# A change to a kernel

A Trainium2 kernel in raw Bass. Each change is traced through the code before it is run; then its result is given, and at the end why.

## The inputs

From the reference program:

~~~python
D_MODEL = 1024
BATCH = 1
SEQ = 256
DEPTH = 2
CHUNK = 64
Q_BLOCK = 128
RMS_EPS = 1e-6
FOX_HEADS = 4
FOX_HEAD_DIM = 64
DSA_HEADS = 4
DSA_HEAD_DIM = 64
DSA_KV_RANK = 128
IDX_HEADS = 8
IDX_HEAD_DIM = 32
IDX_TOPK = 256
RWKV_HEADS = 8
RWKV_HEAD_DIM = 64
RWKV_W_LORA = 64
RWKV_A_LORA = 64
RWKV_V_LORA = 32
RWKV_G_LORA = 128
RWKV_LN_EPS = 64e-5
FOX_W = FOX_HEADS * FOX_HEAD_DIM
DSA_W = DSA_HEADS * DSA_HEAD_DIM
RWKV_W = RWKV_HEADS * RWKV_HEAD_DIM
N_BRANCH = 3
GATE_W = N_BRANCH * D_MODEL
D_FF_DENSE = 2816
N_EXPERTS = 8
TOP_K_EXPERTS = 2
D_FF_EXPERT = 3584
FOX_COLS = (FOX_W, FOX_W, FOX_W, FOX_HEADS)
DSA_COLS = (DSA_W, DSA_KV_RANK, IDX_HEADS * IDX_HEAD_DIM, IDX_HEAD_DIM, IDX_HEADS)
RWKV_COLS = (RWKV_W, RWKV_W, RWKV_W, RWKV_W_LORA, RWKV_A_LORA, RWKV_G_LORA)
FOX_IN = sum(FOX_COLS)
DSA_IN = sum(DSA_COLS)
RWKV_IN = sum(RWKV_COLS)
D_IN = FOX_IN + DSA_IN + RWKV_IN + GATE_W
kernel_name = "hybrid_fox_dsa_rwkv7_moe_trunk"
~~~

The reference program's inputs, by name, type and shape:

~~~text
x: float32 [1, 256, 1024]
w_in: float32 [2, 1024, 6316]
b_gate: float32 [2, 3072]
g_mix: float32 [2, 1024]
fox_f_bias: float32 [2, 4]
dsa_kv_norm: float32 [2, 128]
dsa_w_uk: float32 [2, 4, 64, 128]
dsa_w_uv: float32 [2, 4, 128, 64]
rwkv_mu: float32 [2, 1792]
rwkv_w0: float32 [2, 512]
rwkv_w_up: float32 [2, 64, 512]
rwkv_a0: float32 [2, 512]
rwkv_a_up: float32 [2, 64, 512]
rwkv_g_up: float32 [2, 128, 512]
rwkv_k_k: float32 [2, 512]
rwkv_k_a: float32 [2, 512]
rwkv_r_k: float32 [2, 8, 64]
rwkv_ln_g: float32 [2, 512]
rwkv_ln_b: float32 [2, 512]
vres_down: float32 [1, 1024, 32]
vres_mu: float32 [1, 32]
vres_up: float32 [1, 32, 512]
vres_v0: float32 [1, 512]
p_fox: float32 [2, 256, 1024]
p_dsa: float32 [2, 256, 1024]
p_rwkv: float32 [2, 512, 1024]
w_out: float32 [2, 1024, 1024]
g_ffn: float32 [2, 1024]
ffn_w_gate: float32 [1, 1024, 2816]
ffn_w_up: float32 [1, 1024, 2816]
ffn_w_down: float32 [1, 2816, 1024]
router_w: float32 [1, 1024, 8]
router_b: float32 [1, 8]
moe_w_gate: float32 [1, 8, 1024, 3584]
moe_w_up: float32 [1, 8, 1024, 3584]
moe_w_down: float32 [1, 8, 3584, 1024]
g_final: float32 [1024]
~~~

## The kernel

This version passes the check below. Parts that the changes do not touch are left out, as marked.

~~~python
from contextlib import ExitStack
import concourse.bass as bass
from concourse import mybir
F32 = mybir.dt.float32
I32 = mybir.dt.int32
ALU = mybir.AluOpType
ACT = mybir.ActivationFunctionType
AX = mybir.AxisListType.X
PE_ENGINE = mybir.EngineType.PE
P = 128
D = 1024
KD = D // P
T = 256
NT = T // P
# ... lines 15 to 31 left out
NE = 8
FFE = 3584
NIT = 10
NPOS = 2 * NIT
LN_EPS = 64e-5
DECAY = 0.6065306597126334
NEG = -1e30
SLOT = KD * 512
CAP = 96
SCAP = 64
NG = CAP // 32
GROUPS = (NG, SCAP // 32)
NSLOT = sum(GROUPS)
NMAIN = NE // 2
# ... lines 46 to 52 stand in the diff
    with ctx:
        base = (nc.sbuf_base + 63) // 64 * 64
        end = nc.sbuf_usable_end
        cursor = [base]
        def place(name, shape, at=None, dt=F32):
# ... lines 58 to 60 left out
            if at is None:
                at = cursor[0]
                cursor[0] = (at + n + 31) // 32 * 32
            assert at + n <= end, (name, at + n, end)
            return nc.alloc_sbuf_tensor_at(name, shape, dt, offset=at)
        def overlay(at, limit, items):
            made = {}
            for name, shape in items:
# ... lines 69 to 75 left out
        ident = place("ident", [P, P])
# ... lines 77 to 88 left out
        iota = place("iota", [P, P])
        tab = place("tab", [1, NPOS + 2], dt=I32)
# ... lines 91 to 122 left out
        sq = place("sq", [P, KD, T])
        ring0 = cursor[0]
        NS, NSE = 3, 8
        slots = [place(f"slot{i}", [P, SLOT], ring0 + i * SLOT * 4) for i in range(NSE)]
# ... lines 127 to 152 left out
        aa, kk, kp, bb = (R2[n] for n in ("aa", "kk", "kp", "bb"))
# ... lines 154 to 186 left out
        xt = place("xt", [P, NT, D], r1)
# ... lines 188 to 190 left out
        E = overlay(moe0, end, [("ht", [P, NT, D]), ("xg", [P, NG, KD, 32]), ("Ys", [P, NG, 256]),
# ... lines 192 to 200 left out
        (ht, xg, Ys, SpT, Sl, Sp, lg, mr, sl, eqr, csr, nr, gt, ex, pos) = (E[n] for n in (
            "ht", "xg", "Ys", "SpT", "Sl", "Sp", "lg", "mr", "sl", "eqr", "csr", "nr", "gt", "ex", "pos"))
# ... lines 203 to 205 left out
        (tot, ekey, rank, small, place2, over, extra, cb, first, capx, count) = (E[n] for n in (
            "tot", "ekey", "rank", "small", "place2", "over", "extra", "cb", "first", "capx", "count"))
        eid, base, posI, gateI = (E[n] for n in ("eid", "base", "posI", "gateI"))
        F = overlay(lora0, lora1, [("gs", [P, NG, 512]), ("av", [P, NG, 512])])
        gs, av = F["gs"], F["av"]
        aT = place("aT", [P, NG, 16, 32], sq0)
        banks = [ctx.enter_context(nc.psum_tensor(f"bank{i}", [P, 512], F32)) for i in range(8)]
        def sem(name):
            return ctx.enter_context(nc.semaphore(name))
        S = {n: sem(n) for n in (
            "consts", "rows_in", "gmix_in", "gmix", "tok_std", "tok_inv", "diag", "x_in", "smallw_in", "vecs", "sq_ready", "std_ready", "h_ready",
            "x_ready", "squares", "added", "fox_z", "fox_e", "fox_l", "fox_F", "max_ready", "exp_ready", "p_ready",
            "css", "cstd", "cn_ready", "sel_ready", "shift_ready", "k_ready", "tanh_ready", "masks", "amasks", "w_zero",
            "cum_ready", "ksq", "kinv", "kk_ready", "rk_ready", "exps_ready", "ar_ready", "ginv",
            "v_ready", "lo_ready", "t_first", "ti_ready", "t_copied", "x_copied", "gn_ready", "gsq", "gstd", "o_ready", "merged",
# ... lines 221 to 226 left out
        slot_full = [sem(f"slot_full{i}") for i in range(NSE)]
        bank_full = [sem(f"bank_full{i}") for i in range(8)]
        bank_done = [sem(f"bank_done{i}") for i in range(8)]
        def need(eng, name, value):
            assert value > 0
            eng.wait_ge(S[name], value)
        def stepper(eng, name):
            n = [0]
            def step(ins):
                ins.then_inc(S[name], 1)
                n[0] += 1
# ... lines 238 to 266 left out
        loads = [0] * NSE
        load_at = {}
        def open_slot(pe, name):
# ... lines 270 to 273 left out
            pe.wait_ge(slot_full[s], 16 * loads[s])
# ... lines 275 to 279 left out
        def ring_at(n):
            return (n + NS) % NSE
        w_in = a["w_in"]
        def c3(t, k, n):
            return t[:, 0:k * n].rearrange("p (k n) -> p k n", k=k)
        def v2(bank):
            return bank[:, :].rearrange("p (m t) -> p m t", m=2)
# ... lines 287 to 294 left out
        def _(pe):
# ... lines 296 to 322 left out
            def token_sums(b, src, ks, first, last):
                for k in ks:
                    for tt in range(NT):
                        ins = mm(b[:, tt:tt + 1], src[:, k, tt * P:(tt + 1) * P], ones[:, 0:1],
                                 start=first and k == ks[0] and tt == 0, stop=last and k == ks[-1],
                                 skip_group_check=True)
# ... lines 329 to 364 left out
            for l in range(DEPTH):
# ... lines 366 to 475 left out
                half = {}
# ... lines 477 to 658 left out
                def filler():
                    nm, src, off, g, j = fill.pop(0)
                    n = f"{l}{nm}{g}"
                    if nm == "pd" and g == 0 and j == 0:
                        pe.wait_ge(slot_full[load_at[L + "pa"][0]], 16 * load_at[L + "pa"][1])
# ... lines 664 to 691 left out
                for c in range(NC):
# ... lines 693 to 712 left out
                    if c < NC - 1:
# ... lines 714 to 720 left out
                        for j in range(4):
                            for u in range(2):
                                ins = mm(bz[hs(u), j * HD:(j + 1) * HD], bt[hs(q), tt, head(u, j)],
                                         SA[hs(q), tt, col(u, j)], start=False, stop=j == 3,
                                         skip_group_check=True)
# ... lines 726 to 842 left out
                if l == 0:
# ... lines 844 to 849 left out
                    def dense(i, nf, first, last):
                        sl3 = [(sturn[0] + s) % NS for s in range(3)]
                        for s, name in enumerate(("gate", "up")):
                            si = sl3[s]
                            pe.wait_ge(slot_full[si], 16 * (loads[si] + 1) + i * 16)
# ... lines 855 to 866 left out
                        si = sl3[2]
                        pe.wait_ge(slot_full[si], 16 * (loads[si] + 1) + i * 16)
                        w = c3(slots[si], nf, D)
                        for g in range(nf // 2):
                            pe.wait_ge(bank_done[2 + g], fills[2 + g] + i + 1)
                            for m in range(KD):
                                for k in range(2 * g, 2 * g + 2):
                                    ins = mm(v2(banks[4 + m // 2])[:, m % 2, :], w[:, k, m * P:(m + 1) * P],
                                             hid[:, k, :], start=first and k == 0, stop=last and k == nf - 1,
                                             skip_group_check=True)
# ... lines 877 to 879 left out
                    for bi in range(4, 8):
                        mm(banks[bi][:, 0:1], cst[:, 0:1].broadcast_to([P, P]), cst[:, 0:1],
                           start=True, stop=False, skip_group_check=True).then_inc(bank_full[bi], 1)
# ... lines 883 to 902 left out
            loop_fill["e"] = (list(fills), list(loads))
            for bi in range(8):
                pe.wait_ge(bank_done[bi], fills[bi])
            def strip(t, p):
                return t.rearrange("r (b q c) -> r q b c", q=4, c=32)[:, p]
            def gather(ng):
                for g in range(ng):
                    for tt in range(NT):
                        for p in range(4):
                            ins = mm(banks[g][32 * p:32 * p + 32, 0:256].rearrange("s (b c) -> s b c", c=32),
                                     Sl[:, tt, 32 * g:32 * g + 32], strip(ht[:, tt, :], p),
                                     start=tt == 0, stop=tt == NT - 1)
                    ins.then_inc(S["xg_full"], 1)
            def scatter(ng):
                for j in range(2):
                    for g in range(ng):
                        for p in range(4):
                            ins = mm(v2(banks[SCAT[p]])[:, j, :], Ys[32 * p:32 * p + 32, g, j * P:(j + 1) * P],
# ... lines 921 to 1004 stand in the diff
                            ins = nc.tensor.transpose(o[:, tt * P:(tt + 1) * P],
# ... lines 1006 to 1038 stand in the diff
        def _(sp):
            def vec(tile, row, ap):
                n = ap.shape[0]
                sp.dma_start(rows[row:row + n, tile, :], ap).then_inc(S["rows_in"], 16)
            def lk(ap):
                return ap.rearrange("l (k p) -> (l k) p", p=P)
            sp.dma_start(xt[:, :, :], a["x"][0].rearrange("(t p) d -> p t d", p=P)).then_inc(S["x_in"], 16)
            sp.dma_start(rows[0:16, 0, :], lk(a["g_mix"])).then_inc(S["gmix_in"], 16)
            def load(name, width, views):
# ... lines 1048 to 1051 left out
                for i, (dst, src) in enumerate(views(slots[s])):
                    assert i == 0
                    sp.dma_start(dst, src).then_inc(slot_full[s], 16)
# ... lines 1055 to 1077 left out
            for l in range(DEPTH):
                L = f"{l}"
                load(L + "w0", 512, columns(l, FOX0, 512))
                if l == 0:
# ... lines 1082 to 1094 left out
                    sp.dma_start(b_rt[:, :], a["router_b"].broadcast_to([P, NE])).then_inc(S["rows_in"], 16)
# ... lines 1096 to 1101 left out
                sp.dma_start(w[:, :, 0:260], wv[:, :, FOX0 + 512:FOX0 + 772]).then_inc(slot_full[s], 16)
# ... lines 1103 to 1121 left out
                sp.dma_start(w[:, 2:4, :], a["p_dsa"][l].rearrange("(k p) n -> p k n", p=P)).then_inc(slot_full[s], 16)
                def paced(name, part, k, src, after):
# ... lines 1124 to 1128 left out
                    for i in range(4):
# ... lines 1130 to 1134 left out
                        else:
                            ins.then_inc(slot_full[s], 16)
# ... lines 1137 to 1143 left out
                if l == 0:
# ... lines 1145 to 1149 left out
                    for si, t_, src in ((0, c3(slots[sl3[0]], KD, 512), wg[:, :, 0:512]),
# ... lines 1151 to 1154 left out
                        sp.dma_start(t_, src).then_inc(slot_full[sl3[si]], 16)
                    with sp.Fori(1, DI) as i:
# ... lines 1157 to 1159 left out
                        sp.dma_start(c3(slots[sl3[0]], KD, 512), srcs[0]).then_inc(slot_full[sl3[0]], 16)
                        sp.wait_ge(bank_full[3], fl[3] + i)
                        sp.dma_start(c3(slots[sl3[1]], KD, 512), srcs[1]).then_inc(slot_full[sl3[1]], 16)
                        sp.wait_ge(S["down_done"], i)
                        sp.dma_start(c3(slots[sl3[2]], 4, D), srcs[2]).then_inc(slot_full[sl3[2]], 16)
                    c0 = DI * 512
                    sp.wait_ge(bank_full[1], fl[1] + DI)
                    sp.dma_start(c3(slots[sl3[0]], KD, 256), wg[:, :, c0:FF]).then_inc(slot_full[sl3[0]], 16)
                    sp.wait_ge(bank_full[3], fl[3] + DI)
                    sp.dma_start(c3(slots[sl3[1]], KD, 256), wu[:, :, c0:FF]).then_inc(slot_full[sl3[1]], 16)
                    sp.wait_ge(S["down_done"], DI)
                    sp.dma_start(c3(slots[sl3[2]], 2, D), wd[:, c0 // P:FF // P, :]).then_inc(slot_full[sl3[2]], 16)
# ... lines 1172 to 1177 left out
            def expert(e, free):
                n = 0
                for t_, half in ((mg, 0), (mu, 0), (mg, 1), (md, 0), (mu, 1), (md, 1)):
                    c0, width = HALVES[half]
                    nb_ = width // P
                    for q in range(4):
# ... lines 1184 to 1191 left out
                        sp.dma_start(dst, src.rearrange("o p k n -> (o p) k n")).then_inc(slot_full[ring_at(n)], 16)
                        n += 1
            need(sp, "merged", 8)
            def first_free(n):
# ... lines 1196 to 1198 left out
                if n >= NSE:
                    sp.wait_ge(S["slots_used"], n - NSE + 1)
            expert(0, first_free)
            sp.wait_ge(S["tab_ready"], 2)
            rest = sp.value_load(tab[0:1, NPOS + 1:NPOS + 2], min_val=1, max_val=NPOS - 1)
            with sp.Fori(0, rest) as i:
                e = sp.value_load(tab[0:1, bass.ds(i + 1, 1)], min_val=0, max_val=NE - 1)
                def free(n):
                    sp.wait_ge(S["slots_used"], i * NLOAD + (NLOAD + n - NSE + 1))
                expert(e, free)
            sp.dma_start(grow[:, :], a["g_final"].rearrange("(o d) -> o d", o=1).broadcast_to([P, D])).then_inc(S["g_row"], 16)
            for tt in range(NT):
                sp.wait_ge(S["out_tok"], 4 * tt + 4)
                sp.dma_start(out[0, tt * P:(tt + 1) * P, :], xt[:, tt, :]).then_inc(S["stored"], 16)
            sp.wait_ge(S["stored"], 16 * NT)
        @block.gpsimd
        def _(gp):
            count, sync = stepper(gp, "pool_step")
            def step(ins):
                count(ins)
                sync()
# ... lines 1220 to 1290 left out
            for l in range(DEPTH):
# ... lines 1292 to 1300 left out
                for lev in range(1, NLEV - 1):
                    for tt in range(NT):
# ... lines 1303 to 1308 left out
                        nc.gpsimd.tensor_tensor(Lo[:, tt, :, :], Bm[:, tt, :, :, 0, :].rearrange("p u j t -> p (u j) t"),
                                                level[:, lev:lev + 1, :].broadcast_to([P, 8, HC]),
                                                ALU.mult).then_inc(S["lo_ready"], 1)
                    if lev == 1:
                        need(gp, "lo_ready", l * (NLEV - 2) * NT + NT)
                        for q in range(2):
                            nc.gpsimd.memset(Tf[64 * q + 32:64 * q + 64, :, :, 0:32], 0.0).then_inc(S["t_copied"], 1)
                        need(gp, "t_copied", 6 * l + 2)
                need_sb(gp, f"{l}z{NLEV - 2}")
                need(gp, "lo_ready", (l + 1) * (NLEV - 2) * NT)
# ... lines 1319 to 1322 left out
                o = nsqs[l]
                for g in range(1, 3):
                    need(gp, "squares", 4 * (2 * l + 1) + g + 1)
                    if g > 1:
                        need(gp, "added", 2 * l + 1)
# ... lines 1328 to 1336 stand in the diff
            step, sync = stepper(act, "scalar_step")
            need(act, "consts", 1)
            def copy(o, i, scale=1.0):
                return A(o, i, ACT.Copy, scale=scale)
            def evac(name, o, sel=lambda b: b[:, :], scale=1.0):
                b = take(act, name)
                done(copy(o, sel(b), scale), name)
            def norm_sq(n, dst, x_part):
                for g in range(4):
                    x_part(g)
                    A(dst[:, 2 * g:2 * g + 2, :], x[:, 2 * g:2 * g + 2, :], ACT.Square,
                      scale=1 / 32).then_inc(S["squares"], 1)
# ... lines 1349 to 1362 left out
            def exps(n, l):
                for part, buf in enumerate((L0, L1b)):
                    need(act, "max_ready", 2 * n + part + 1)
                    for hh in range(4):
                        A(buf[:, hh, :], buf[:, hh, :], ACT.Exp, bias=st[:, 2 * (n % 2) + part, 1, hh:hh + 1],
                          scale=0.125, accum_out=st[:, 2 * (n % 2) + part, 2, hh:hh + 1]
                          ).then_inc(S["exp_ready"], 1)
            for l in range(DEPTH):
# ... lines 1371 to 1389 left out
                A(ccs[:, :], b[:, 0:T], ACT.Square, scale=KV ** -0.5).then_inc(S["css"], 1)
# ... lines 1391 to 1397 left out
                A(ft[:, :], ft[:, :], ACT.Exp, scale=-1.0).then_inc(S["fox_e"], 1)
# ... lines 1399 to 1475 left out
                A(em[:, :, :].rearrange("p j (c t) -> p j c t", c=NC), cumc[:, :, :, 1:], ACT.Exp,
                  scale=DECAY).then_inc(S["exps_ready"], 1)
# ... lines 1478 to 1508 left out
                for g in range(2):
                    need_sb(act, f"{l}gm{g}")
                    A(ysq[:, 2 * g:2 * g + 2, :], ym[:, 2 * g:2 * g + 2, :], ACT.Square, scale=0.125).then_inc(S["gsq"], 1)
# ... lines 1512 to 1520 left out
                if l == 0:
                    norm_std(2 * l + 1)
                    fl, _, _ = loop_fill["d"]
                    def silu(i, nf):
                        for g in range(nf // 2):
                            act.wait_ge(bank_full[g], i + (fl[g] + 1))
                            act.wait_ge(bank_done[2 + g], i + fl[2 + g])
                            A(hsig[:, 2 * g:2 * g + 2, :], v2(banks[g]), ACT.Silu).then_inc(bank_done[g], 1)
                    with act.Fori(0, DI) as i:
                        silu(i, 4)
                    silu(DI, 2)
            b = take(act, "rt")
            A(rst[:, :], b[:, 2 * NE:2 * NE + NT], ACT.Sqrt, bias=cst[:, 1:2]).then_inc(S["std_tok"], 1)
            need(act, "route", 1)
            need(act, "rs_tok", 1)
            for tt in range(NT):
                ins = A(ex[:, tt, :], lg[:, tt, :], ACT.Exp, bias=nr[:, tt:tt + 1])
                ins.then_inc(S["route_e"], 1)
# ... lines 1539 to 1578 stand in the diff
        @block.vector
        def _(dve):
            V = nc.vector
            tt_ = V.tensor_tensor
            step, sync = stepper(dve, "vector_step")
# ... lines 1584 to 1641 left out
            for l in range(DEPTH):
# ... lines 1643 to 1726 left out
                def shift(t0, t1, last=None, out=None):
# ... lines 1728 to 1730 left out
                    for t in range(t0, t1):
# ... lines 1732 to 1734 left out
                        if last and t == t1 - 1:
                            ins.then_inc(S[last], 1)
# ... lines 1737 to 1930 left out
                for g in range(4):
# ... lines 1932 to 1936 left out
                    tt_(sq[:, 2 * g:2 * g + 2, :], o, gates[:, 2 * g:2 * g + 2, :], ALU.add).then_inc(S["merged"], 1)
# ... lines 1938 to 1950 left out
                V.memset(cst[:, 6:7], 0.0).then_inc(S["x_ready"], 1)
                if l == 0:
# ... lines 1953 to 1963 left out
                    for g in range(4):
# ... lines 1965 to 1969 left out
                        tt_(o, o, v2(banks[4 + g]), ALU.add).then_inc(bank_done[4 + g], 1)
                    for g in range(4):
                        dve.wait_ge(bank_done[4 + g], fl[4 + g] + 1)
                    V.memset(cst[:, 6:7], 0.0).then_inc(S["x_ready"], 1)
# ... lines 1974 to 2025 left out
            def pick(where, ng):
                for t in range(NT):
                    ins = V.tensor_scalar(Sl[:, t, 0:32 * ng], iota[:, 0:32 * ng], where(t), None, ALU.is_equal)
                return ins
            V.memset(cst[:, 6:7], 0.0).then_inc(S["av_done"], 3)
            pick(lambda t: pos[:, t, 0:1], NG).then_inc(S["sel_item"], 1)
# ... lines 2032 to 2037 left out
            step(V.scalar_tensor_tensor(out=place2[:, :], in0=small[:, :], scalar=1.0 - 2 * NMAIN, in1=place2[:, :],
                                        op0=ALU.mult, op1=ALU.add))
            step(V.scalar_tensor_tensor(out=over[:, :], in0=small[:, :], scalar=float(CAP - SCAP), in1=over[:, :],
                                        op0=ALU.mult, op1=ALU.add))
            step(V.tensor_scalar(capx[:, :], small[:, :], float(SCAP - CAP), float(CAP), ALU.mult, ALU.add))
# ... lines 2043 to 2047 left out
            sync()
            step(V.tensor_tensor_scan(cb[:, :], extra[:, :], extra[:, :], 0.0, ALU.add, ALU.max))
            sync()
            def turn_slots(g):
                V.transpose(xg[:, g, :, :].rearrange("p k c -> p (k c)"), banks[g][:, 0:256]).then_inc(S["xg_done"], 1)
# ... lines 2053 to 2059 stand in the diff
                return t.unsqueeze(1).broadcast_to([P, NPOS, NE])
            def by_expert(t):
                return t.unsqueeze(2).broadcast_to([P, NPOS, NE])
            step(tt_(oh[:, :, :], by_expert(iota[:, 0:NPOS]), by_place(place2[:, :]), ALU.is_equal))
            step(tt_(ohx[:, :, :], by_expert(kj[:, :]), by_place(cb[:, :]), ALU.is_lt))
            sync()
            V.tensor_copy(tab[0:1, NPOS:NPOS + 2], count[:, :]).then_inc(S["tab_ready"], 1)
            step(tt_(ohf[:, :, :], by_expert(kj[:, :]), by_place(first[:, :]), ALU.is_lt))
            step(V.scalar_tensor_tensor(out=capx[:, :], in0=first[:, :], scalar=-float(CAP), in1=capx[:, :],
# ... lines 2069 to 2075 left out
            step(tt_(ohf[:, :, :], oh[:, :, :], by_place(iota[:, 0:NE]), ALU.mult))
# ... lines 2077 to 2081 left out
            V.tensor_copy(tab[0:1, 0:NPOS], eid[0:1, :]).then_inc(S["tab_ready"], 1)
            for src, dst in ((pos, posI), (gt, gateI)):
                step(tt_(pr[:, :, :, :], oh[:, :, :].unsqueeze(1).broadcast_to([P, NT, NPOS, NE]),
                         src[:, :, :].unsqueeze(2).broadcast_to([P, NT, NPOS, NE]), ALU.mult))
                sync()
                step(V.tensor_reduce(out=dst[:, :, :], in_=pr[:, :, :, :], op=ALU.add, axis=AX))
# ... lines 2088 to 2131 stand in the diff
                V.tensor_reduce(out=frs[:, t:t + 1], in_=fsq[:, t, :], op=ALU.add, axis=AX).then_inc(S["fin_sum"], 1)
                need(dve, "fin_ready", t + 1)
# ... lines 2134 to 2140 stand in the diff
        "rwkv_w0", "rwkv_w_up", "rwkv_a0", "rwkv_a_up", "rwkv_g_up", "rwkv_k_k", "rwkv_k_a", "rwkv_r_k",
        "rwkv_ln_g", "rwkv_ln_b", "vres_down", "vres_mu", "vres_up", "vres_v0", "p_fox", "p_dsa",
        "p_rwkv", "w_out", "g_ffn", "ffn_w_gate", "ffn_w_up", "ffn_w_down", "router_w", "router_b",
        "moe_w_gate", "moe_w_up", "moe_w_down", "g_final"]
def kernel(**inputs):
# ... lines 2146 to 2155 left out
    o = nc.dram_tensor("out_0", (1, T, D), F32, kind="ExternalOutput").ap()
# ... lines 2157 to 2159 left out
~~~

## The check

Each version is built for the chip and then run in the instruction-level simulator with its race detector on. The run must end, and the outputs must be finite and agree with the reference within bounds. A version can fail by a data race, a semaphore race, a deadlock, NaN or inf, wrong values, a read of memory that it has not written, or a refusal by the build. The simulator fills memory that was never written with NaN and refuses most reads of bytes that still belong to an earlier tile.

## Change 1, to the kernel above

~~~diff
--- before.py
+++ after.py
@@ -46,7 +46,7 @@
 HALVES = ((0, 512), (2048, 384))
 NLOAD = 24
 SCAT = (3, 4, 5, 7)
-FIN = (5, 3, 4, 6, 7, 0, 1, 2)
+FIN = (2, 5, 7, 0)
 NSMALL = 17
 def trunk(nc, a, out):
     ctx = ExitStack()
@@ -921,84 +921,61 @@
                                      SpT[32 * p:32 * p + 32, g, :], start=g == 0, stop=g == ng - 1)
                             if j == 1 and g == ng - 1:
                                 ins.then_inc(S["s_full"], 1)
-            pe.wait_ge(S["sel_item"], 1)
-            gather(NG)
-            item_reg = nc.alloc_registers("item", engines=[PE_ENGINE])
-            nc.regs_mov(item_reg, 0)
-            pe.br("item_loop")
-            with nc.body("item_loop", valid_engines=[PE_ENGINE]):
-                i = nc.snap(item_reg, min_val=0, max_val=NIT - 1)
-                for s, ng in enumerate(GROUPS):
-                    ahead = GROUPS[1 - s]
-                    done_half = (2 * NG * s, 2 * NG * s + ng)
-                    def slot(n):
-                        n += NLOAD * s
-                        si, r = ring_at(n), n // NSE
-                        pe.wait_ge(slot_full[si], i * 96 + 16 * (loads[si] + r + 1))
-                        return slots[si]
-                    def scatter_add():
-                        if s:
-                            pe.wait_ge(S["spt_done"], i * 3 + 3)
-                            pe.wait_ge(S["ys_act"], i * 2 + 2)
-                            pe.wait_ge(S["ys_dve"], i + 1)
-                        else:
-                            pe.wait_ge(S["spt_done"], i * 3 + 1)
-                            pe.wait_ge(S["ys_act"], i * 2 + 1)
-                        scatter(ahead)
-                    def project(full, n0, width, b0, free, between=None):
-                        for q in range(4):
-                            if q == 2 and between is not None:
-                                between()
-                            w = c3(slot(n0 + q), 2, 4 * width)
-                            for g in range(ng):
-                                if q == 0 and free is not None:
-                                    free(g)
-                                for kk in range(2):
-                                    k = 2 * q + kk
-                                    for p in range(4):
-                                        o = banks[b0 + g][32 * p:32 * p + 32, 0:width]
-                                        ins = mm(o.rearrange("s (b c) -> s b c", c=32), xg[:, g, k, :],
-                                                 strip(w[:, kk, :], p), start=k == 0, stop=k == KD - 1)
-                                if q == 3 and g < ng - 1:
-                                    ins.then_inc(S[full], 1)
-                            ins.then_inc(S["slots_used"], 1)
-                    def down(half, n0, q):
-                        nb_ = HALVES[half][1] // P
-                        w = c3(slot(n0 + q), nb_, D)
+            def item(s, i, j, last=False, hint=False):
+                ng, ahead, marked = GROUPS[s], GROUPS[1 - s], None
+                half_at = (2 * NG * s, 2 * NG * s + ng)
+                def slot(n):
+                    n += NLOAD * s
+                    si, r = ring_at(n), n // NSE
+                    pe.wait_ge(slot_full[si], i * 96 + 16 * (loads[si] + r + 1))
+                    return slots[si]
+                def added(n):
+                    pe.wait_ge(S["x_done"], i * 8 + n if s else j * 8 + (4 + n))
+                def scatter_add():
+                    if s:
+                        pe.wait_ge(S["spt_done"], i * 3 + 2)
+                        pe.wait_ge(S["ys_act"], i * 2 + 1)
+                        pe.wait_ge(S["ys_dve"], i + 1)
+                    else:
+                        pe.wait_ge(S["spt_done"], j * 3 + 3)
+                        pe.wait_ge(S["ys_act"], j * 2 + 2)
+                    scatter(ahead)
+                def project(full, n0, width, b0, free, between=None):
+                    for q in range(4):
+                        if q == 2 and between is not None:
+                            between()
+                        w = c3(slot(n0 + q), 2, 4 * width)
                         for g in range(ng):
-                            if q == 0:
-                                pe.wait_ge(S["aT_done"], i * 10 + (done_half[half] + g + 1))
-                                if half == 0 and g == 2:
-                                    pe.wait_ge(S["x_done"], i * 8 + 4)
-                            o = banks[7][:, 0:256] if g == 2 else banks[6][:, 256 * g:256 * g + 256]
-                            for b in range(nb_):
+                            if q == 0 and free is not None:
+                                free(g)
+                            for kk in range(2):
+                                k = 2 * q + kk
                                 for p in range(4):
-                                    ins = mm(o[32 * p:32 * p + 32, :], aT[:, g, nb_ * q + b, :],
-                                             w[:, b, 256 * p:256 * p + 256],
-                                             start=half == 0 and q == 0 and b == 0 and g != 1,
-                                             stop=half == 1 and q == 3 and b == nb_ - 1, skip_group_check=True)
-                            if half == 1 and q == 3 and g == 1 and ng > 2:
-                                ins.then_inc(S["d_full"], 1)
+                                    o = banks[b0 + g][32 * p:32 * p + 32, 0:width]
+                                    ins = mm(o.rearrange("s (b c) -> s b c", c=32), xg[:, g, k, :],
+                                             strip(w[:, kk, :], p), start=k == 0, stop=k == KD - 1)
+                            if q == 3 and g < ng - 1:
+                                ins.then_inc(S[full], 1)
                         ins.then_inc(S["slots_used"], 1)
-                    def gate_bank(g):
-                        pe.wait_ge(S["xg_done"], i * 5 + (NG * s + g + 1))
-                    def up_bank(g):
-                        pe.wait_ge(S["x_done"], i * 8 + (4 * s + g + 1))
-                    def gate_bank_again(g):
-                        pe.wait_ge(S["gs_done"], i * 10 + (done_half[0] + g + 1))
-                    project("gate_full", 0, 512, 0, gate_bank, scatter_add)
-                    project("up_full", 4, 512, 3, up_bank)
-                    project("gate_full", 8, 384, 0, gate_bank_again)
-                    if s:
-                        pe.wait_ge(S["tab_ready"], 2)
-                        items = pe.value_load(tab[0:1, NPOS:NPOS + 1], min_val=1, max_val=NIT - 1)
-                    for q in range(4):
-                        down(0, 12, q)
-                    project("up_full", 16, 384, 3, None)
-                    for q in range(4):
-                        down(1, 20, q)
-                        if s and q == 2:
-                            near_end = pe.mark_branch_hint_location()
+                def down(half, n0, q):
+                    nb_ = HALVES[half][1] // P
+                    w = c3(slot(n0 + q), nb_, D)
+                    for g in range(ng):
+                        if q == 0:
+                            pe.wait_ge(S["aT_done"], i * 10 + (half_at[half] + g + 1))
+                            if half == 0 and g == 2 and j is not None:
+                                added(4)
+                        o = banks[7][:, 0:256] if g == 2 else banks[6][:, 256 * g:256 * g + 256]
+                        for b in range(nb_):
+                            for p in range(4):
+                                ins = mm(o[32 * p:32 * p + 32, :], aT[:, g, nb_ * q + b, :],
+                                         w[:, b, 256 * p:256 * p + 256],
+                                         start=half == 0 and q == 0 and b == 0 and g != 1,
+                                         stop=half == 1 and q == 3 and b == nb_ - 1, skip_group_check=True)
+                        if half == 1 and q == 3 and g == 1 and ng > 2:
+                            ins.then_inc(S["d_full"], 1)
+                    ins.then_inc(S["slots_used"], 1)
+                def selection_t():
                     for g in range(ng):
                         o = banks[4][:, 0:256] if g == 2 else banks[3][:, 256 * g:256 * g + 256]
                         for tt in range(NT):
@@ -1006,33 +983,67 @@
                                                       Sp[:, tt, g, :, :].rearrange("p r c -> p (r c)"), ident[:, :])
                         if g:
                             ins.then_inc(S["spt_full"], 1)
+                def token_rows(p):
+                    for tt in range(NT):
+                        for k in range(2 * p, 2 * p + 2):
+                            mm(banks[FIN[p]][:, tt * 256 + (k % 2) * P:tt * 256 + (k % 2) * P + P],
+                               x[:, k, tt * P:(tt + 1) * P], ident[:, :], start=tt == 0 and k % 2 == 0, stop=False,
+                               skip_group_check=True)
+                def gate_bank(g):
+                    pe.wait_ge(S["xg_done"], i * 5 + (NG * s + g + 1))
+                def up_bank(g):
+                    added(g + 1)
+                def gate_bank_again(g):
+                    pe.wait_ge(S["gs_done"], i * 10 + (half_at[0] + g + 1))
+                project("gate_full", 0, 512, 0, gate_bank, None if j is None else scatter_add)
+                project("up_full", 4, 512, 3, None if j is None else up_bank)
+                project("gate_full", 8, 384, 0, gate_bank_again)
+                if last:
+                    added(4)
+                for q in range(4):
+                    down(0, 12, q)
+                    if last and q < 3:
+                        token_rows(q)
+                project("up_full", 16, 384, 3, None)
+                for q in range(4):
+                    down(1, 20, q)
+                    if last and q == 0:
+                        selection_t()
+                    if last and q == 1:
+                        token_rows(3)
+                    if hint and q == 2:
+                        marked = pe.mark_branch_hint_location()
+                if not last:
+                    selection_t()
                     pe.wait_ge(S["sel_item"], i * 2 + (s + 2))
                     gather(ahead)
+                return marked
+            pe.wait_ge(S["sel_item"], 1)
+            gather(NG)
+            item(0, 0, None)
+            pe.wait_ge(S["tab_ready"], 2)
+            rounds = pe.value_load(tab[0:1, NPOS:NPOS + 1], min_val=1, max_val=NIT - 1)
+            item_reg = nc.alloc_registers("item", engines=[PE_ENGINE])
+            nc.regs_mov(item_reg, 0)
+            pe.br("item_loop")
+            with nc.body("item_loop", valid_engines=[PE_ENGINE]):
+                j = nc.snap(item_reg, min_val=0, max_val=NIT - 1)
+                item(1, j, j)
+                near_end = item(0, j + 1, j, hint=True)
                 nc.regs_alu(item_reg, item_reg, 1, op=ALU.add)
-                pe.br_lt(item_reg, items, on_true="item_loop", on_false="item_end").branch_hint(near_end)
+                pe.br_lt(item_reg, rounds, on_true="item_loop", on_false="item_end").branch_hint(near_end)
             nc.switch_bb("item_end")
-            pe.wait_ge(S["x_done"], items * 8)
-            pe.wait_ge(S["spt_done"], items * 3 + 1)
-            def token_rows(n):
-                tt, p = n // 4, n % 4
-                for k in range(2 * p, 2 * p + 2):
-                    mm(banks[FIN[n]][:, (k % 2) * P:(k % 2) * P + P], x[:, k, tt * P:(tt + 1) * P], ident[:, :],
-                       start=k % 2 == 0, stop=False, skip_group_check=True)
-            for n in range(3):
-                token_rows(n)
-            pe.wait_ge(S["ys_act"], items * 2 + 1)
-            token_rows(3)
-            pe.wait_ge(S["ys_dve"], items)
-            token_rows(4)
-            pe.wait_ge(S["xg_done"], items * 5 + 3)
-            for n in range(5, 8):
-                token_rows(n)
+            item(1, rounds, rounds, last=True)
+            pe.wait_ge(S["spt_done"], rounds * 3 + 3)
+            pe.wait_ge(S["ys_act"], rounds * 2 + 2)
+            pe.wait_ge(S["ys_dve"], rounds + 2)
             last = GROUPS[-1]
             for tt in range(NT):
                 for g in range(last):
                     for p in range(4):
-                        ins = mm(banks[FIN[4 * tt + p]][:, 0:256], SpT[32 * p:32 * p + 32, g, tt * P:(tt + 1) * P],
-                                 Ys[32 * p:32 * p + 32, g, :], start=False, stop=g == last - 1, skip_group_check=True)
+                        ins = mm(banks[FIN[p]][:, 256 * tt:256 * tt + 256],
+                                 SpT[32 * p:32 * p + 32, g, tt * P:(tt + 1) * P], Ys[32 * p:32 * p + 32, g, :],
+                                 start=False, stop=g == last - 1, skip_group_check=True)
                         if g == last - 1:
                             ins.then_inc(S["fin_full"], 1)
         @block.sync
@@ -1328,9 +1339,6 @@
                     nc.gpsimd.tensor_tensor(o[:, 0:2, :], o[:, 0:2, :], o[:, 2 * g:2 * g + 2, :],
                                             ALU.add).then_inc(S["added"], 1)
                 need(gp, "added", 2 * l + 2)
-            need(gp, "x_ready", 3)
-            nc.gpsimd.memset(Ys[:, :, :], 0.0).then_inc(S["ys_act"], 1)
-            nc.gpsimd.memset(SpT[:, :, :], 0.0).then_inc(S["spt_done"], 1)
         @block.scalar
         def _(act):
             A = nc.scalar.activation
@@ -1539,40 +1547,48 @@
             for tt in range(NT):
                 for g in range(2):
                     evac(f"ht{tt}{g}", ht[:, tt, 512 * g:512 * g + 512], scale=rst[:, tt:tt + 1])
+            def item(s, i, last=False):
+                ng = GROUPS[s]
+                def silu(half):
+                    width = HALVES[half][1]
+                    for g in range(ng):
+                        if g < ng - 1:
+                            act.wait_ge(S["gate_full"], i * 6 + (4 * s + (ng - 1) * half + g + 1))
+                        else:
+                            act.wait_ge(S["slots_used"], i * (2 * NLOAD) + (NLOAD * s + (4, 12)[half]))
+                        if half:
+                            act.wait_ge(S["av_done"], i * 10 + (NG + 2 * NG * s + g + 1))
+                        elif s:
+                            act.wait_ge(S["av_done"], i * 10 + (2 * NG + g + 1))
+                        else:
+                            act.wait_ge(S["av_done"], i * 10 + min(g + 2, NG))
+                        A(gs[:, g, 0:width], banks[g][:, 0:width], ACT.Silu).then_inc(S["gs_done"], 1)
+                silu(0)
+                silu(1)
+                act.wait_ge(S["spt_full"], i * 3 + (2 * s + 1))
+                A(SpT[:, 0:2, :], v2(banks[3]), ACT.Copy).then_inc(S["spt_done"], 1)
+                if s:
+                    act.wait_ge(S["slots_used"], i * (2 * NLOAD) + 2 * NLOAD)
+                else:
+                    act.wait_ge(S["spt_full"], i * 3 + 2)
+                    A(SpT[:, 2, :], banks[4][:, 0:256], ACT.Copy).then_inc(S["spt_done"], 1)
+                    act.wait_ge(S["d_full"], i + 1)
+                if last:
+                    A(Ys[:, 0, :], banks[6][:, 0:256], ACT.Copy).then_inc(S["ys_act"], 1)
+                else:
+                    A(Ys[:, 0:2, :], v2(banks[6]), ACT.Copy).then_inc(S["ys_act"], 1)
+            item(0, 0)
             act.wait_ge(S["tab_ready"], 2)
-            items = act.value_load(tab[0:1, NPOS:NPOS + 1], min_val=1, max_val=NIT - 1)
-            with act.Fori(0, items) as i:
-                for s, ng in enumerate(GROUPS):
-                    def silu(half):
-                        width = HALVES[half][1]
-                        for g in range(ng):
-                            if g < ng - 1:
-                                act.wait_ge(S["gate_full"], i * 6 + (4 * s + (ng - 1) * half + g + 1))
-                            else:
-                                act.wait_ge(S["slots_used"], i * (2 * NLOAD) + (NLOAD * s + (4, 12)[half]))
-                            if half:
-                                act.wait_ge(S["av_done"], i * 10 + (NG + 2 * NG * s + g + 1))
-                            elif s:
-                                act.wait_ge(S["av_done"], i * 10 + (2 * NG + g + 1))
-                            else:
-                                act.wait_ge(S["av_done"], i * 10 + min(g + 2, NG))
-                            A(gs[:, g, 0:width], banks[g][:, 0:width], ACT.Silu).then_inc(S["gs_done"], 1)
-                    silu(0)
-                    silu(1)
-                    act.wait_ge(S["spt_full"], i * 3 + (2 * s + 1))
-                    A(SpT[:, 0:2, :], v2(banks[3]), ACT.Copy).then_inc(S["spt_done"], 1)
-                    if s:
-                        act.wait_ge(S["slots_used"], i * (2 * NLOAD) + 2 * NLOAD)
-                    else:
-                        act.wait_ge(S["spt_full"], i * 3 + 2)
-                        A(SpT[:, 2, :], banks[4][:, 0:256], ACT.Copy).then_inc(S["spt_done"], 1)
-                        act.wait_ge(S["d_full"], i + 1)
-                    A(Ys[:, 0:2, :], v2(banks[6]), ACT.Copy).then_inc(S["ys_act"], 1)
+            rounds = act.value_load(tab[0:1, NPOS:NPOS + 1], min_val=1, max_val=NIT - 1)
+            with act.Fori(0, rounds) as j:
+                item(1, j)
+                item(0, j + 1)
+            item(1, rounds, last=True)
             A(junk[:, :], cst[:, 4:5], ACT.Sqrt)
             for tt in range(NT):
                 for p in range(4):
                     need(act, "fin_full", 4 * tt + p + 1)
-                    A(sq[:, 4 * tt + p, :], banks[FIN[4 * tt + p]][:, 0:256], ACT.Square, scale=1 / 32,
+                    A(sq[:, 4 * tt + p, :], banks[FIN[p]][:, 256 * tt:256 * tt + 256], ACT.Square, scale=1 / 32,
                       accum_out=fsq[:, tt, p:p + 1]).then_inc(S["fin_sq"], 1)
                 need(act, "fin_sum", tt + 1)
                 A(frs[:, tt:tt + 1], frs[:, tt:tt + 1], ACT.Sqrt, bias=cst[:, 1:2]).then_inc(S["fin_ready"], 1)
@@ -2053,7 +2069,7 @@
             for g in range(NG):
                 dve.wait_ge(S["xg_full"], g + 1)
                 turn_slots(g)
-            step(V.tensor_scalar(count[:, 0:1], cb[0:1, NE - 1:NE], float(NMAIN), None, ALU.add))
+            step(V.tensor_scalar(count[:, 0:1], cb[0:1, NE - 1:NE], NMAIN - 1.0, None, ALU.add))
             step(V.tensor_scalar(count[:, 1:2], cb[0:1, NE - 1:NE], 2.0, 2.0 * NMAIN - 1.0, ALU.mult, ALU.add))
             step(tt_(first[:, :], cb[:, :], extra[:, :], ALU.subtract))
             def by_place(t):
@@ -2088,44 +2104,58 @@
                 sync()
             step(tt_(posI[:, :, :], posI[:, :, :], base[:, :].unsqueeze(1).broadcast_to([P, NT, NPOS]), ALU.subtract))
             sync()
-            dve.wait_ge(S["tab_ready"], 2)
-            items = dve.value_load(tab[0:1, NPOS:NPOS + 1], min_val=1, max_val=NIT - 1)
-            with dve.Fori(0, items) as i:
-                for s, ng in enumerate(GROUPS):
-                    ahead = GROUPS[1 - s]
-                    half_at = (2 * NG * s, 2 * NG * s + ng)
-                    slots4 = iota[:, 0:32 * ng].rearrange("p (g c) -> p g c", c=32).unsqueeze(2).broadcast_to(
-                        [P, ng, 4, 32])
-                    def act_up(half):
-                        width = HALVES[half][1]
-                        for g in range(ng):
-                            if g < ng - 1:
-                                dve.wait_ge(S["up_full"], i * 6 + (4 * s + (ng - 1) * half + g + 1))
-                            else:
-                                dve.wait_ge(S["slots_used"], i * (2 * NLOAD) + (NLOAD * s + (8, 20)[half]))
-                            dve.wait_ge(S["gs_done"], i * 10 + (half_at[half] + g + 1))
-                            tt_(av[:, g, 0:width], gs[:, g, 0:width], banks[3 + g][:, 0:width],
-                                ALU.mult).then_inc(S["av_done"], 1)
-                            dve.wait_ge(S["av_done"], i * 10 + (NG + half_at[half] + g + 1))
-                            V.transpose(aT[:, g, 0:width // 32, :].rearrange("p b c -> p (b c)"),
-                                        av[:, g, 0:width]).then_inc(S["aT_done"], 1)
+            def item(s, i, j, last=False):
+                ng, ahead = GROUPS[s], GROUPS[1 - s]
+                half_at = (2 * NG * s, 2 * NG * s + ng)
+                slots4 = iota[:, 0:32 * ng].rearrange("p (g c) -> p g c", c=32).unsqueeze(2).broadcast_to([P, ng, 4, 32])
+                def at(t, tt, n):
+                    c = i * 2 + (s + n)
+                    return t[:, tt, c:c + 1] if j is None else t[:, tt, bass.ds(c, 1)]
+                def act_up(half):
+                    width = HALVES[half][1]
+                    for g in range(ng):
+                        if g < ng - 1:
+                            dve.wait_ge(S["up_full"], i * 6 + (4 * s + (ng - 1) * half + g + 1))
+                        else:
+                            dve.wait_ge(S["slots_used"], i * (2 * NLOAD) + (NLOAD * s + (8, 20)[half]))
+                        dve.wait_ge(S["gs_done"], i * 10 + (half_at[half] + g + 1))
+                        tt_(av[:, g, 0:width], gs[:, g, 0:width], banks[3 + g][:, 0:width],
+                            ALU.mult).then_inc(S["av_done"], 1)
+                        dve.wait_ge(S["av_done"], i * 10 + (NG + half_at[half] + g + 1))
+                        V.transpose(aT[:, g, 0:width // 32, :].rearrange("p b c -> p (b c)"),
+                                    av[:, g, 0:width]).then_inc(S["aT_done"], 1)
+                if j is not None:
                     for p in range(4):
-                        dve.wait_ge(S["s_full"], i * 8 + (4 * s + p + 1))
+                        dve.wait_ge(S["s_full"], i * 8 + (p + 1) if s else j * 8 + (p + 5))
                         o = x[:, 2 * p:2 * p + 2, :]
                         tt_(o, o, v2(banks[SCAT[p]]), ALU.add).then_inc(S["x_done"], 1)
-                    pick(lambda t: posI[:, t, bass.ds(i * 2 + (s + 1), 1)], ahead)
-                    for t in range(NT):
-                        ins = V.tensor_scalar(Sp[:, t, 0:ng, :, :], slots4, posI[:, t, bass.ds(i * 2 + s, 1)],
-                                              gateI[:, t, bass.ds(i * 2 + s, 1)], ALU.is_equal, ALU.mult)
-                    ins.then_inc(S["sel_item"], 1)
-                    act_up(0)
-                    act_up(1)
-                    if ng > 2:
-                        dve.wait_ge(S["slots_used"], i * (2 * NLOAD) + NLOAD)
-                        V.tensor_copy(Ys[:, 2, :], banks[7][:, 0:256]).then_inc(S["ys_dve"], 1)
+                if not last:
+                    if j is None:
+                        dve.wait_ge(S["xg_full"], NG)
+                    pick(lambda t: at(posI, t, 1), ahead)
+                for t in range(NT):
+                    ins = V.tensor_scalar(Sp[:, t, 0:ng, :, :], slots4, at(posI, t, 0), at(gateI, t, 0),
+                                          ALU.is_equal, ALU.mult)
+                ins.then_inc(S["sel_item"], 1)
+                act_up(0)
+                act_up(1)
+                if ng > 2:
+                    dve.wait_ge(S["slots_used"], i * (2 * NLOAD) + NLOAD)
+                    V.tensor_copy(Ys[:, 2, :], banks[7][:, 0:256]).then_inc(S["ys_dve"], 1)
+                if last:
+                    dve.wait_ge(S["slots_used"], i * (2 * NLOAD) + 2 * NLOAD)
+                    V.tensor_copy(Ys[:, 1, :], banks[6][:, 256:512]).then_inc(S["ys_dve"], 1)
+                else:
                     for g in range(ahead):
                         dve.wait_ge(S["xg_full"], i * 5 + (NG + 2 * s + g + 1))
                         turn_slots(g)
+            item(0, 0, None)
+            dve.wait_ge(S["tab_ready"], 2)
+            rounds = dve.value_load(tab[0:1, NPOS:NPOS + 1], min_val=1, max_val=NIT - 1)
+            with dve.Fori(0, rounds) as j:
+                item(1, j, j)
+                item(0, j + 1, j)
+            item(1, rounds, rounds, last=True)
             need(dve, "g_row", 16)
             for t in range(NT):
                 need(dve, "fin_sq", 4 * t + 4)
@@ -2134,7 +2164,7 @@
                 step(V.reciprocal(frs[:, t:t + 1], frs[:, t:t + 1]))
                 sync()
                 for p in range(4):
-                    V.scalar_tensor_tensor(out=xt[:, t, 256 * p:256 * p + 256], in0=banks[FIN[4 * t + p]][:, 0:256],
+                    V.scalar_tensor_tensor(out=xt[:, t, 256 * p:256 * p + 256], in0=banks[FIN[p]][:, 256 * t:256 * t + 256],
                                            scalar=frs[:, t:t + 1], in1=grow[:, 256 * p:256 * p + 256],
                                            op0=ALU.mult, op1=ALU.mult).then_inc(S["out_tok"], 1)
 _INS = ["x", "w_in", "b_gate", "g_mix", "fox_f_bias", "dsa_kv_norm", "dsa_w_uk", "dsa_w_uv", "rwkv_mu",
~~~

### Trace

1. Diff in order.
 - `FIN` shrinks from eight banks to four, (2, 5, 7, 0).
 - PE: the item loop becomes `item(s, i, j, last, hint)`. One first half-round is peeled, the loop runs (1, j) then (0, j+1), and one last half-round is peeled. Token rows and the final scatter use two 256-column halves of each `FIN` bank.
 - Pool: the memsets of `Ys` and `SpT` go, with one increment each of `ys_act` and `spt_done`.
 - ACT: the same peeling. The last `Ys` copy takes only group 0, and the squares read `FIN[p]` halves.
 - DVE: `count` becomes `NMAIN - 1.0`. Peeling again, and the last half-round copies `Ys[:, 1, :]`. The output reads `FIN[p]` halves.

2. Trip counts. Previously items = cb+4 pairs; now rounds = cb+3. The half-rounds number 1 + 2·rounds + 1 = 2(cb+4). SP issues expert 0 and then `rest` = 2cb+7, which is also 2(cb+4). Since cb is at least 0, rounds is at least 3, so the body-first PE loop is sound. The counts agree.

3. `spt_done` without the memset. Half 0 adds 2 and half 1 adds 1.
 - Item (1, 0) scatters item (0, 0) and waits `i * 3 + 2` = 2.
 - Item (0, 1) waits `j * 3 + 3` = 3.
 - Item (1, 1) waits 5, and 2+1+2 = 5.
 - The end waits 3r+3, and the total is 2+3r+1.
 `ys_act` waits 1, 2, 3 and finally 2r+2, with one increment per half-round and 2r+2 half-rounds. `ys_dve` gets 1 from the first item, r from the loop and 1 from the last, giving the r+2 waited for. All are met exactly.

4. `s_full` and `x_done`. Item (1, j) takes 8j+1 to 8j+4; item (0, j+1) takes 8j+5 to 8j+8. DVE waits `i * 8 + (p + 1)` or `j * 8 + (p + 5)`, and `added` mirrors that. In the first item j is None, so no add, scatter or `added` occurs on either engine. In the last item `added(4)` waits 8r+4, the last residual add, before `token_rows` reads `x`.

5. Does anything now read `Ys` or `SpT` unwritten? The first scatter is in item (1, 0), with `ahead` = 3 groups. `SpT[:, 0:2]` and `SpT[:, 2]` come from ACT in item (0, 0); `Ys[:, 0:2]` from ACT and `Ys[:, 2]` from DVE. Step 3's waits cover all four writes. The memsets had no other reader.

6. Selection tiles. The first `pick` overwrites `Sl`, which the opening gather reads; `dve.wait_ge(S["xg_full"], NG)` closes that. Later picks follow the `s_full` waits, which PE reaches after the gather. `Sp` is read by `selection_t` after the `aT_done` waits, which DVE raises after writing `Sp`; the queue is FIFO. The last item skips `pick`, gather and `turn_slots` together, so no wait is orphaned.

7. Indices into the 20 columns. With rounds at most 9, j is at most 8. Item (1, j) reaches 2j+2 = 18, item (0, j+1) reaches 2(j+1)+1 = 19, and the last item uses 2·9+1 = 19. All are in bounds. Slot waits keep `i * 96`: 48 loads over 8 slots at 16 each, as before.

8. Banks in the last half-round, where ng is 2: gate uses 0 and 1, up 3 and 4, down 6. `token_rows(0..2)` writes 2, 5 and 7. Bank 2's last silu lies behind the `aT_done` that the preceding item (0) waited for. Banks 5 and 7 were scatter banks, closed by `added(4)`; bank 7's older down result was closed by `ys_dve`. `token_rows(3)` writes bank 0 after `down(1, 20, 0)` waited for both groups' half-1 `aT_done`, hence their silu. The early `selection_t` writes bank 3 behind the same wait.

9. Accumulation bits. In each `FIN` bank the first write (tt 0, even k) has start, clearing the bank; the other three 128-column blocks overwrite cleared columns. The later scatter adds with start False. By the Trainium skill's PSUM page this gives the right sums.

10. Who touches bank 6 at the end? ACT waits `slots_used` at `i * (2 * NLOAD) + 2 * NLOAD` and reads `banks[6][:, 0:256]`. DVE waits for the same value and reads `banks[6][:, 256:512]`. One PE increment releases both, and neither waits for the other. The bytes are disjoint, but the bank and all four quadrants are shared. The Trainium skill's PSUM page says any two engines on one bank × quadrant at once collide, ACT-read with DVE-read included, even at disjoint columns.

11. The `FIN` halves. After tt 0, p 0, PE raises `fin_full` to 1, and ACT squares `banks[2][:, 0:256]`. PE goes through p 1 to 3 and then writes `banks[2][:, 256:512]` for tt 1. No PE wait stands between tt 0 and tt 1, so nothing holds that write until ACT's read of bank 2 ends. The same holds for banks 5, 7 and 0. Before the change each (tt, p) had its own bank.

12. The DVE output pass. After `fin_ready` 1, DVE reads `FIN[0..3]` columns 0:256 with `scalar_tensor_tensor`. ACT, having issued that Sqrt, proceeds to tt 1 and reads columns 256:512 of the same four banks, waiting only for `fin_full`. Again no edge orders them. DVE's operands are otherwise legal: one PSUM input and one SBUF tensor.

13. Weighing. Counts, indices, first reads and accumulation close. What stays open includes same-bank access by two engines in these places: bank 6 first (step 10), then PE write against ACT read (step 11), then ACT against DVE (step 12). Step 10 is met first, with a common release making overlap likely. The bytes never overlap, so a check by bytes alone would let all three through; a check by bank would not. The forecast is a PSUM bank conflict, with a pass as the serious alternative.

Verdict before the run: it fails with a data race (chance of passing: 45 in 100).

### Result

The version failed with a data race.

~~~text
PsumBankConflict: PSUM bank conflict (core 0): Activation READ(bank6) and the earlier DVE READ(bank6) both use PSUM bank 6, partitions 0-31, and nothing orders them: the earlier instruction is DVE instruction #746 and engine Activation is only synchronized with DVE instructions through #745.
Prior Instruction I-10101 : DVE TensorCopy wait:S[slots_used]>=R[DVE_tmp_10098] out=[dt.float32@Ys_179_set+256:[[768, 128], [1, 256]]] in=[dt.float32@bank6_set+256:[[512, 128], [1, 256]]]  update:S[ys_dve]++1
Current Instruction I-8546 : ACT Activation wait:S[slots_used]>=R[Activation_tmp_8543] out=[dt.float32@Ys_179_set:[[768, 128], [1, 256]]] in=[dt.float32@bank6_set:[[512, 128], [1, 256]], 0, 1, 0] func=ActivationFunctionType.Copy  update:S[ys_act]++1
~~~

## Trying a fix

Step 10 found this: Activation I-8546 and DVE I-10101 read bank6 on the same slots_used release, unordered (synchronized through #745, needed #746). A wait of DVE on ys_act closes it. Steps 11 and 12 are the same slip on the FIN halves, so fin_full and fin_sq waits go in too.

~~~diff
--- before.py
+++ after.py
@@ -1588,5 +1588,5 @@
             for tt in range(NT):
                 for p in range(4):
-                    need(act, "fin_full", 4 * tt + p + 1)
+                    need(act, "fin_full", p + 5)
                     A(sq[:, 4 * tt + p, :], banks[FIN[p]][:, 256 * tt:256 * tt + 256], ACT.Square, scale=1 / 32,
                       accum_out=fsq[:, tt, p:p + 1]).then_inc(S["fin_sq"], 1)
@@ -2145,4 +2145,5 @@
                 if last:
                     dve.wait_ge(S["slots_used"], i * (2 * NLOAD) + 2 * NLOAD)
+                    dve.wait_ge(S["ys_act"], i * 2 + 2)
                     V.tensor_copy(Ys[:, 1, :], banks[6][:, 256:512]).then_inc(S["ys_dve"], 1)
                 else:
@@ -2165,4 +2166,5 @@
                 sync()
                 for p in range(4):
+                    need(dve, "fin_sq", p + 5)
                     V.scalar_tensor_tensor(out=xt[:, t, 256 * p:256 * p + 256], in0=banks[FIN[p]][:, 256 * t:256 * t + 256],
                                            scalar=frs[:, t:t + 1], in1=grow[:, 256 * p:256 * p + 256],
~~~

ys_act reaches 2 * rounds + 2 only with ACT's last bank 6 read. fin_full at p + 5 means that PE has written both halves of FIN[p]; fin_sq at p + 5 means that ACT has read both. ACT's second squares need only fin_full and its own earlier Sqrt, for which DVE's sum comes before the new waits, so no cycle forms. The remaining risk is a fault elsewhere in the tail that the bank 6 stop hid, such as wrong values. Chance of passing: 85 in 100.

The patched version passed the check.

The run confirms that the three waits together pass; the patched version was not run on a chip. It cures the fault. It gives up the overlap on bank 6, so the split copy now runs ACT first and DVE second, that of ACT's tile 0 squares with PE's writes of tile 1 to the same bank, and that of DVE's tile 0 output with ACT's tile 1 squares on the same bank. The `FIN` hunks were not tested alone, so no run proves that they were needed; at `t` = 1 the `fin_sq` wait adds nothing.

## Why change 1 failed

The deciding rule stands in the message, and the Trainium skill's PSUM page states it too: two engines may not use one bank × 32-partition quadrant at once, two reads included, even at disjoint columns. Before the change ACT alone evacuated bank 6, and each (tt, p) result had a `FIN` bank of its own.

On a chip (not run) the failing version could be harmed: that page measured `PSUM_COLLISION`, status 1004 and wrong read data where such reads overlap. The common release makes overlap likely.

The trace in hindsight. Step 10 decided it, and the counts of steps 2, 3 and 4 hold on a recount: 2(cb+4) half-rounds, `spt_done` 3r+3, `ys_act` 2r+2, `x_done` 8r+4. Steps 11 and 12 named further conflicts on the `FIN` halves. The failing run stopped before them, so no run showed either, but the code supports both, and the patched version orders both. The doubt whether the check goes by bytes or by bank is settled: by bank.

To carry over. When an evacuation of one PSUM bank is split between ACT and DVE, or two results are packed into column halves of one bank, check order by bank and quadrant, not by bytes: a release of two engines by the same semaphore value does not by itself order them with each other.
